# A change to a kernel

A Trainium2 kernel in raw Bass. Each change is traced through the code before it is run; then its result is given, and at the end why.

## The inputs

From the reference program:

~~~python
D_MODEL = 1024
BATCH = 1
SEQ = 256
DEPTH = 1
DEC_BATCH = 8
DEC_SEQ = 16
PAST_LEN = 128
CHUNK = 64
Q_BLOCK = 128
N_MEM = 256
H_R = 4
DK_R = 64
DV_R = 128
ROPE_BASE = 10000.0
H_F = 8
D_F = 64
H_M = 4
D_M = 128
N_BRANCH = 3
N_GROUPS = 4
E_PER_GROUP = 8
D_EXPERT = 256
TOP_K = 2
EPS = 1e-6
RQK_W = H_R * DK_R
RV_W = H_R * DV_R
FOX_W = H_F * D_F
MEM_W = H_M * D_M
GATE_W = N_BRANCH * D_MODEL
SPLIT_SIZES = (RQK_W, RQK_W, RV_W, RV_W, FOX_W, FOX_W, FOX_W, H_F, MEM_W, GATE_W)
SPLIT_POINTS = tuple(sum(SPLIT_SIZES[:i + 1]) for i in range(len(SPLIT_SIZES) - 1))
N_IN = sum(SPLIT_SIZES)
kernel_name = 'hybrid_retention_fox_hmoe_stream_step'
F32 = jnp.float32
~~~

The reference program's inputs, by name, type and shape:

~~~text
x_prompt: float32 [1, 256, 1024]
x_sample: float32 [8, 16, 1024]
state_ret: float32 [1, 8, 4, 64, 128]
cache_fox_k: float32 [1, 8, 128, 8, 64]
cache_fox_v: float32 [1, 8, 128, 8, 64]
cache_fox_logf: float32 [1, 8, 128, 8]
cache_mem_k: float32 [1, 8, 256, 4, 128]
cache_mem_v: float32 [1, 8, 256, 4, 128]
mem_prompt: float32 [1, 256, 1024]
g_norm1: float32 [1, 1024]
w_in: float32 [1, 1024, 6664]
b_forget: float32 [1, 8]
g_fox_q: float32 [1, 64]
g_fox_k: float32 [1, 64]
g_mem_q: float32 [1, 128]
g_mem_in: float32 [1, 1024]
w_mem_kv: float32 [1, 1024, 1024]
g_mem_k: float32 [1, 128]
g_ret_out: float32 [1, 128]
w_br_ret: float32 [1, 512, 1024]
w_br_fox: float32 [1, 512, 1024]
w_br_mem: float32 [1, 512, 1024]
w_out: float32 [1, 1024, 1024]
g_norm2: float32 [1, 1024]
w_route_group: float32 [1, 1024, 4]
b_route_group: float32 [1, 4]
w_route_expert: float32 [1, 1024, 32]
b_route_expert: float32 [1, 32]
w_exp_gate: float32 [1, 4, 8, 1024, 256]
w_exp_up: float32 [1, 4, 8, 1024, 256]
w_exp_down: float32 [1, 4, 8, 256, 1024]
~~~

## The kernel

This version passes the check below. Parts that the changes do not touch are left out, as marked.

~~~python
from contextlib import ExitStack
import numpy as np
import concourse.bass as bass
from concourse import mybir
ALU = mybir.AluOpType
ACT = mybir.ActivationFunctionType
F32 = mybir.dt.float32
F32R = mybir.dt.float32r
AX = mybir.AxisListType.X
P = 128
D = 1024
KT = D // P
T = 3
TOK = T * P
SEQ, NB, NI, PAST, NMEM = 256, 8, 16, 128, 256
HR, HF, HM = 4, 8, 4
NG, NE, DE = 4, 8, 256
EPS = 1e-6
BIG = 1e30
GRAN = 2 * 512
CHUNKS = ([("mem", 8, 2)] * 2 + [("in", 8, 3)] * 7 + [("gate", 8, 3)] * 6 + [("br", 4, 3)] * 6 + [("out", 8, 3)] * 2)
C_MK, C_MV, C_RQK, C_RV, C_RG, C_FQ, C_FK, C_MQ, C_FV = range(9)
C_GATE, C_BR, C_OUT = 9, 15, 21
FIRST = [sum(c[1] // 2 for c in CHUNKS[:i]) for i in range(len(CHUNKS) + 1)]
NGRAN = FIRST[-1]
RAW_SLOTS, PART_SLOTS, PIECES = 4, 3, 18
CONST = {}
_at = 0
for _name, _n in (("ident", P), ("upper", P), ("ones", P), ("ownbatch", P), ("maskwin", 240), ("upper_in_batch", P),
                  ("zeros_causal", 256), ("cos", T * 32), ("sin", T * 32), ("decay_s", HR * P), ("kdec", T * HR),
                  ("inbatch", NB), ("headsum", P), ("onehead", HF), ("rowsel", NB * HF), ("pick", NI), ("rev4", T * 4), ("rev8", T * 8)):
    CONST[_name] = (_at, _n)
    _at += _n
N_CONST = _at
CONST2 = {}
_at = 0
for _name, _n in (("before", P), ("iota1", 512), ("slot", 4), ("token_row", T), ("first_slot", T * 36), ("caps", T * 36)):
    CONST2[_name] = (_at, _n)
    _at += _n
N_CONST2 = _at
CAP = P // 2
NR = NG * NE + NG
PAIRS = NG * NE // 2
QUADS = NG * NE // 4
GAIN = {}
_at = 0
for _name, _n in (("fox_q", 64), ("fox_k", 64), ("mem_q", 128), ("mem_k", 128), ("ret", 128), ("forget", 8), ("route", 36)):
    GAIN[_name] = (_at, _n)
    _at += _n
N_GAIN = _at
def schedule():
    s = []
    ahead = 2
    for g in range(ahead + 1):
        s += [("prep_mem", 2 * g), ("prep_mem", 2 * g + 1), ("split", g)]
    s += [("prep_mem", 6), ("prep_mem", 7)]
    split = ahead + 1
    prep = {1: [("prep_x", k) for k in range(3)], 2: [("prep_x", k) for k in range(3, 6)], 3: [("prep_x", 6), ("prep_x", 7), ("prep_ff",)], 9: [("norm1",)]}
    def granule(g):
        nonlocal split
        while split < min(g + 1 + ahead, NGRAN):
            s.append(("split", split))
            split += 1
        s.append(("k", g))
        s.extend(prep.get(g, []))
    for c in range(C_GATE):
        for g in range(FIRST[c], FIRST[c + 1]):
            granule(g)
            if g == FIRST[C_RQK] + 2:
                s += [("evac", C_MK), ("post", C_MK), ("evac", C_MV), ("post", C_MV)]
            elif g == FIRST[c] and c > C_RQK:
                s += [("evac", c - 1), ("post", c - 1)]
            if g == FIRST[C_FV] + 1:
                s.append(("forget",))
            if g == FIRST[C_FV] + 2:
                s.append(("forget_turn",))
    s.append(("evac", C_GATE - 1))
    s.append(("post", C_GATE - 1))
    pairs = [[("foxp", hp * 2 + hl, t) for hl in range(2)] for t in range(2) for hp in range(4)]
    pairs += [[("memp", h, t) for t in range(2)] for h in range(HM)]
    units = pairs[0] + pairs[1]
    for j, pair in enumerate(pairs[2:]):
        units += [("foxs", j, 0)] * (j < NB) + pair
    early = len(units)
    units += [("mems", bp, 0) for bp in range(NB // 2)]
    gates = iter(range(FIRST[C_GATE], FIRST[C_BR]))
    def gate(evacs=s):
        g = next(gates)
        granule(g)
        if g + 1 in FIRST:
            evacs.append(("evac", chunk_at[g]))
    chunk_at = [c for c in range(len(CHUNKS)) for _ in range(FIRST[c], FIRST[c + 1])]
    for i in range(20):
        s.append(("turn", i))
        if i in (4, 11, 19):
            gate()
    s.append(("decay_sums",))
    gate()
    s += [("ret_s", 0), ("ret_s", 1), ("decay_query",)]
    gate()
    s += [("ret_o", 0), ("ret_s", 2), ("ret_o", 1), ("ret_s", 3)]
    gate()
    s += [("ret_o", 2), ("ret_o", 3)]
    gate()
    s.append(("ret_norm",))
    gate()
    s += [("ret_t", h) for h in range(HR)]
    gate()
    s.append(("ret_state",))
    gate()
    def opened(i):
        s.append(("unit_S", i))
    def turned(i, two):
        s.append(("unit_p", i))
    def values(i, two):
        s.extend(("unit_v", i + x) for x in range(1 + two))
    def pair(i, before, row):
        opened(i)
        if before is not None:
            turned(before, True)
        if row is not None:
            s.append(("unit_o", row))
        s.extend(("unit_s", i + x) for x in range(2))
        s.extend(("unit_w", i + x) for x in range(2))
        gate()
        if before is not None:
            values(before, True)
    pair(0, None, None)
    pair(2, 0, None)
    foxs = [i for i, u in enumerate(units) if u[0] == "foxs"]
    for j, i in enumerate(foxs):
        opened(i)
        turned(i - 2, True)
        if j:
            s.append(("unit_o", i - 3))
        s += [("unit_s", i), ("unit_w", i)]
        if j in (3, 7):
            gate()
        g = next(gates)
        granule(g)
        values(i - 2, True)
        opened(i + 1)
        turned(i, False)
        s.extend(("unit_s", i + 1 + x) for x in range(2))
        s.extend(("unit_w", i + 1 + x) for x in range(2))
        s.append(("k2", g))
        if g + 1 in FIRST:
            s.append(("evac", chunk_at[g]))
        values(i, False)
        if 1 <= j < 5:
            s.append(("parts", j - 1))
    n = early
    assert foxs[-1] == n - 7
    pair(n - 4, n - 6, n - 7)
    pair(n - 2, n - 4, None)
    s += [("parts", 4), ("parts", 5)]
    assert next(gates, None) is None
    def merge(g):
        s.append(("merge", chunk_at[g]))
    r = FIRST[C_BR]
    s += [("mem_caches",), ("unit_p", n - 2), ("parts", 6), ("parts", 7), ("gates", 0)]
    granule(r)
    s += [("unit_v", n - 2), ("unit_v", n - 1), ("gates", 1)]
    granule(r + 1)
    merge(r + 1)
    s += [("gates", 2), ("gates", 3), ("gates", 4), ("gates", 5), ("unit_S", n), ("unit_s", n)]
    granule(r + 2)
    s += [("unit_w", n), ("unit_S", n + 1), ("unit_s", n + 1)]
    granule(r + 3)
    merge(r + 3)
    s += [("unit_p", n), ("unit_w", n + 1), ("unit_S", n + 2), ("unit_s", n + 2), ("unit_v", n)]
    granule(r + 4)
    s += [("unit_o", n), ("unit_p", n + 1), ("unit_w", n + 2), ("unit_S", n + 3), ("unit_s", n + 3), ("unit_v", n + 1)]
    granule(r + 5)
    s += [("unit_w", n + 3)]
    merge(r + 5)
    s += [("unit_o", n + 1), ("unit_p", n + 2), ("unit_v", n + 2), ("unit_p", n + 3), ("unit_o", n + 2), ("unit_v", n + 3), ("unit_o", n + 3)]
    s += [("attention_done",)] + [("parts", j) for j in range(8, 12)]
    c = C_BR + 4
    granule(FIRST[c] - 2)
    granule(FIRST[c] - 1)
    s.append(("merge", c - 1))
    granule(FIRST[c])
    granule(FIRST[c] + 1)
    s.append(("merge", c))
    granule(FIRST[c + 1])
    s.append(("turn_merged", 0))
    granule(FIRST[c + 1] + 1)
    s.append(("merge", c + 1))
    a, b = FIRST[C_OUT], FIRST[C_OUT + 1]
    granule(a)
    granule(a + 1)
    s.append(("turn_merged", 1))
    granule(a + 2)
    granule(a + 3)
    s.append(("residual", 0))
    granule(b)
    s.append(("squares2", 0))
    granule(b + 1)
    s.append(("turn_x2", 0))
    granule(b + 2)
    s += [("x_parts", 0), ("logits", 0)]
    granule(b + 3)
    s += [("residual", 1), ("squares2", 1), ("turn_x2", 1), ("norm2",), ("logits", 1), ("x_parts", 1), ("route",)]
    return s, units
def moe_schedule():
    s = []
    held = {}
    def plain(what, a, j=0):
        s.append((what, a, j, None, None))
    def step(what, a, j, bank):
        s.append((what, a, j, bank, held.get(bank)))
        held[bank] = (what, a, j)
    plain("pick_group", 0)
    plain("best", 0, 0)
    plain("info", 0)
    plain("best", 0, 1)
    step("compact", 0, 0, 0)
    step("compact", 0, 1, 1)
    s.append(("compact_low", 0, 0, 0, None))
    plain("slots", 0)
    plain("info", 1)
    plain("pick_half", 0, 0)
    s.append(("compact_low", 0, 1, 1, None))
    for j in range(2):
        step("gather_half", 0, j, 5 + j)
    plain("pick_half", 0, 1)
    plain("weights", 0)
    for p in range(PAIRS):
        g, pl = divmod(p, 4)
        more = g + 1 < NG
        step("gu", p, 0, 2 + p % 2)
        if p == 0:
            plain("info", 2)
            for j in range(2):
                step("gather_half", 1, j, 5 + j)
            step("rows", 0, 0, 7)
        plain("slot_weight", p)
        if pl == 0:
            plain("pick", 2 * g + 1)
            if more:
                plain("pick_group", g + 1)
        plain("gu_rest", p)
        if p:
            plain("y_out", p - 1)
            plain("back", p - 1)
        if pl == 2 and more:
            plain("split_rows", g + 1)
        plain("silu", p)
        plain("h", p)
        ring = [7, 2 + (p + 1) % 2]
        def ring_step(what, a, j):
            step(what, a, j, ring[0])
            ring.reverse()
        gathers = pl < 2 or more
        if gathers:
            q = 2 * g + 1 + pl // 2
            outs = []
# ... lines 259 to 290 left out
def program(nc, io):
    steps, units = schedule()
    moe = moe_schedule()
    NU = len(units)
    ctx = ExitStack()
    with ctx:
        base = (nc.sbuf_base + 31) // 32 * 32
        def at(name, shape, offset, dt=F32):
            return nc.alloc_sbuf_tensor_at(name, shape, dt, offset=base + offset)
        def sem(name):
            return ctx.enter_context(nc.semaphore(name))
        KB = 1024
# ... lines 303 to 319 left out
        def cst(name):
            a, n = CONST[name]
            return const[:, a:a + n]
        def gn(name):
            a, n = GAIN[name]
            return gain[:, a:a + n]
        used = [0]
        def sm(n):
            a = used[0]
            used[0] += n
            assert used[0] <= 560
            return small[:, a:a + n]
# ... lines 332 to 374 left out
        NF_ROWS = P
# ... lines 376 to 414 left out
        NRT = 1344
# ... lines 416 to 439 left out
        def cst2(name):
            a, n = CONST2[name]
            return const2[:, a:a + n]
        x2_kept = nc.dram_tensor("x2_kept", [P, T, D], F32, kind="Internal").ap()
        ps = ctx.enter_context(nc.psum_tensor("banks", [P, 8, 512], F32))
# ... lines 445 to 452 left out
        u_s, u_max, u_exp, u_p, u_T, u_Te, u_v, u_oe = (sem(n) for n in ("u_s", "u_max", "u_exp", "u_p", "u_T", "u_Te", "u_v", "u_oe"))
# ... lines 454 to 475 left out
            def __init__(self, eng, s):
                self.eng, self.s, self.n = eng, s, 0
            def __call__(self, ins):
                self.n += 1
                ins.then_inc(self.s, 1)
                self.eng.wait_ge(self.s, self.n)
        I32 = mybir.dt.int32
        def piece_of(e, part):
            return 6 * (e // 2) + 2 * part + e % 2
        def second_in(c):
            return (mem_or_second_k if c % 6 // 2 == 1 else mem_or_second_v)[c % 2]
        def wait_second(pe, c):
            pe.wait_ge(second_in(c), 80)
        def wait_piece(pe, c):
            pe.wait_ge(piece_in[c % PIECES], 16 * (c // PIECES + 1 + (c >= PIECES and c % PIECES < 2)))
        def rsqrt(dve, chain, out, x, n):
            tmp = newton[:, 0:n]
            chain(dve.tensor_scalar(tmp.bitcast(I32), x.bitcast(I32), 1, None, ALU.logical_shift_right))
            chain(dve.tensor_scalar(out.bitcast(I32), tmp.bitcast(I32), -1.0, float(0x5F3759DF), ALU.mult, ALU.add))
            for step in range(3):
                chain(dve.tensor_tensor(tmp, out, out, ALU.mult))
                chain(dve.scalar_tensor_tensor(tmp, tmp, -0.5, x, ALU.mult, ALU.mult))
                ins = dve.scalar_tensor_tensor(out, tmp, 1.5, out, ALU.add, ALU.mult)
                if step < 2:
                    chain(ins)
            return ins
        def bank_of(c, t):
            if c < C_GATE:
                return ((0, 1), (2, 3), (4, 5, 6), (7, 0, 1), (2, 3, 4), (5, 6, 7), (0, 1, 2), (3, 4, 5), (0, 1, 2))[c][t]
            if c < C_BR + 4:
                return t
            return 3 * ((c - C_BR + 1) % 2) + t
        def last_user(c, t):
            for b in range(c - 1, -1, -1):
                for u in range(CHUNKS[b][2]):
                    if bank_of(b, u) == bank_of(c, t):
                        return b, u
            return None
        def wait_bank(pe, c, t):
            if last_user(c, t) is None:
                return
            b, u = last_user(c, t)
            if b >= C_BR:
                pe.wait_ge(br_mul, 3 * (b - C_BR) + u + 1)
            elif u == CHUNKS[b][2] - 1:
                pe.wait_ge(acc_evac, b + 1)
            else:
                pe.wait_ge(tile_evac[u], b + 1 if u == 0 else b - 1)
        chunk_of = [c for c in range(len(CHUNKS)) for _ in range(FIRST[c], FIRST[c + 1])]
        Z_OF = {C_FQ: 0, C_FK: 1, C_RV: 2, C_RG: 3, C_RQK: 4, C_FV: 5, C_MQ: 6}
        GATE_SLOT = [0, 1, 6, 4, 2, 3]
        TURN_BANK = [6, 7, 6, 7, 6, 7, 3, 4]
        LOGITS = 5
        RET_O, RET_T = (6, 7, 5, 3), (4, 6, 7, 5)
        MERGED_BANK = (6, 7, 3, 4, 6, 7, 0, 1)
        turns = [(name, j) for name in ("rqk", "fq", "fk", "mq", "mk") for j in range(4)]
        GAMMA_N = [float((1.0 - 2.0 ** (-5.0 - h)) ** NI) for h in range(HR)]
        SINGLE = [u[0] != "foxp" or u[1] % 2 == 1 for u in units]
        ROWED = [u[0] in ("foxs", "mems") for u in units]
        LAST_FOX = max(j for j, u in enumerate(units) if u[0] == "foxs")
        def group_of(i):
            return sum(SINGLE[:i])
        def row_unit(i):
            return sum(ROWED[:i])
        def last_of(i):
            return SINGLE[i]
        NGROUP = group_of(NU - 1) + 1
        rqk, rv, rg, fq, fk, fv, mq = (z[:, Z_OF[c], :, :] for c in (C_RQK, C_RV, C_RG, C_FQ, C_FK, C_FV, C_MQ))
        POSTED = {C_MK: 1, C_RQK: 2, C_RG: 3, C_FQ: 4, C_FK: 5, C_MQ: 6}
        NORMS = {C_MK: (mk[:, :, :], 8, P, "mem_k", 0), C_FQ: (fq, 24, 64, "fox_q", 1), C_FK: (fk, 24, 64, "fox_k", 2), C_MQ: (mq, 12, P, "mem_q", 3)}
        last_norm = [C_MK, C_FQ, C_FK, C_MQ]
        def fox_slot(b):
            return (3, 2, 0, 1)[b % 4]
        def doubled(i):
            return units[i][0] in ("foxp", "memp")
        def keys(i):
            return P if units[i][0] == "foxp" and units[i][2] == 0 else 256
        def turn_wait(eng, j):
            eng.wait_ge(odd_turned if j % 2 else even_turned, j // 2 + 1)
        def turn_out(eng, copy, i):
            name, j = turns[i]
            eng.wait_ge(turn_ready, i + 1)
            dst = {"rqk": rqkT, "fq": fqT, "fk": fkT, "mq": mqT, "mk": mkT}[name]
            n = NMEM if name == "mk" else TOK
            scale = {"fq": 64 ** -0.5, "mq": P ** -0.5}.get(name, 1.0)
            copy(dst[:, j, :], ps[:, 3 + i % 5, 0:n], scale).then_inc(odd_turned if i % 2 else even_turned, 1)
# ... lines 562 to 568 left out
        def R(n):
            a = rt_used[0]
            rt_used[0] += n
            return rt[:, a:a + n]
# ... lines 573 to 588 left out
        def v(a, n):
            return a.rearrange("p (t n) -> p t n", t=T) if n else a
        def wide(a, n):
            return a.unsqueeze(2).to_broadcast([P, T, n])
        def first_best(dve, chain, values, n, mx, tmp, tmp_mx, onehot, rev):
            chain(dve.tensor_reduce(mx, values, AX, ALU.max))
            chain(dve.tensor_tensor(v(tmp, n), values, wide(mx, n), ALU.is_equal))
            chain(dve.tensor_tensor(v(tmp, n), v(tmp, n), v(cst(rev), n), ALU.mult))
            chain(dve.tensor_reduce(tmp_mx, v(tmp, n), AX, ALU.max))
            chain(dve.tensor_tensor(v(onehot, n), v(tmp, n), wide(tmp_mx, n), ALU.is_equal))
        def route_group(dve, chain):
            dve.wait_ge(x2t_lg_ready, KT + 1)
            L = v(r_l, 36)
# ... lines 602 to 634 left out
        def route_slots(dve, chain):
            dve.wait_ge(rank_ready, 2)
            rank = v(ps[:, 6, 0:T * NR], NR)[:, :, 0:32]
            pos = v(r_pos, NR)[:, :, 0:32]
            chain(dve.tensor_tensor(pos, rank, v(cst2("first_slot"), NR)[:, :, 0:32], ALU.add))
            chain(dve.scalar_tensor_tensor(pos, rank, float(CAP), pos, ALU.is_lt, ALU.mult))
            x3 = r_x[:, 0:64 * T].rearrange("p (t r e) -> p t r e", t=T, r=2)
            chain(dve.tensor_tensor(x3, r_member[:, :, 0:2, 0:32], pos.unsqueeze(2).to_broadcast([P, T, 2, 32]), ALU.mult))
            slots = r_slots.rearrange("p (t r) -> p t r", t=T)[:, :, 0:2]
            chain(dve.tensor_reduce(slots, x3, AX, ALU.add))
            dve.tensor_copy(info_parts[:, :, 0:2, 0], slots).then_inc(info_in, 1)
            dve.tensor_scalar(v(r_keep, NR)[:, :, 0:32], rank, float(CAP), None, ALU.is_lt)
# ... lines 647 to 657 left out
            dve.tensor_tensor(info_parts[:, :, 2:4, 1], w, info_parts[:, :, 2:4, 0].bitcast(F32), ALU.subtract).then_inc(info_in, 1)
            chain(dve.tensor_scalar(r_full[0:1, :], r_full[0:1, :], float(CAP), None, ALU.is_gt))
            dve.scalar_tensor_tensor(overflow[0:1, 0:1], r_full_g[0:1, :], float(P), r_full[0:1, :], ALU.is_gt, ALU.max).then_inc(overflow_ready, 1)
        def overflow_weights(dve, chain):
            over = r_over.rearrange("p (t n) -> p t n", t=T)
            lost = r_x[:, 0:T]
            chain(dve.tensor_scalar(over, r_keep.rearrange("p (t n) -> p t n", t=T)[:, :, 0:32], -1.0, 1.0, ALU.mult, ALU.add))
            chain(dve.tensor_scalar(lost, r_slots.rearrange("p (t r) -> p t r", t=T)[:, :, 2], 0.0, None, ALU.is_equal))
            chain(dve.tensor_tensor(over, over, lost.unsqueeze(2).to_broadcast([P, T, NG * NE]), ALU.max))
            for r, r_wr in enumerate((r_w1, r_w2)):
                m_e = r_member[:, :, r, 0:32]
                chain(dve.tensor_tensor(m_e, m_e, over, ALU.mult))
                chain(dve.tensor_tensor(m_e, m_e, r_wr.unsqueeze(2).to_broadcast([P, T, NG * NE]), ALU.mult))
            chain(dve.tensor_tensor(over, r_member[:, :, 0, 0:32], r_member[:, :, 1, 0:32], ALU.add))
        def xs_of(p, k):
            if p < 2:
                return (xs_odd if k // 4 else xs_even), 2 * p + k // 2 % 2 + 1
            return (xs_odd if k // 2 % 2 else xs_even), 2 * (p // 2) + 2 + k // 4 + 1
        def rows_of(g):
            return g + 1
        def group_of_info(i):
            return max(i - 2, 0)
        def rows_fetched(g):
            return (g + 1) // 2 if g % 2 else g // 2
        def if_overflow(eng):
            eng.wait_ge(overflow_ready, 1)
            return eng.If(eng.value_load(overflow[0:1, 0:1], min_val=0, max_val=1))
        @block.sync
        def _(sp):
            def load(dst, src, s):
                sp.dma_start(dst, src).then_inc(s, 16)
            def granule(g):
                old = g - RAW_SLOTS
                if old >= 0:
                    sp.wait_ge(lo_ready, old + 2)
                load(raw[:, g % RAW_SLOTS, :], io["wstream"][g], raw_in[g % RAW_SLOTS])
            def load_piece(c):
                pair, part, e = c // 6, c % 6 // 2, 2 * (c // 6) + c % 2
                if c >= PIECES:
                    old = c - PIECES
                    sp.wait_ge((gu_half, gu_ready, dn_ready)[old % 6 // 2], old // 6 + (1 if old % 6 // 2 else 2))
                load(piece[c % PIECES][:, :], io["wexp"][e, :, 2048 * part:2048 * part + 2048], piece_in[c % PIECES])
            def load_half(c, half):
                part, e, old = c % 6 // 2, 2 * (c // 6) + c % 2, c - PIECES
                sp.wait_ge((gu_half, gu_ready, dn_ready)[old % 6 // 2], old // 6 + (1 if old % 6 // 2 else 2))
                src = io["wexp"][e, :, 2048 * part:2048 * part + 2048]
                dst, s = piece[c % PIECES], second_in(c) if half else piece_in[c % PIECES]
                if part == 1:
                    load(dst[:, 1024 * half:1024 * half + 1024], src[:, 1024 * half:1024 * half + 1024], s)
                else:
                    cols = slice(512 * half, 512 * half + 512)
                    load(dst[:, :].rearrange("p (f d) -> p f d", f=2)[:, :, cols], src.rearrange("p (f d) -> p f d", f=2)[:, :, cols], s)
            load(gk, io["gk"], s_memT[0])
            load(memT[:, 0:2, :], io["memT"][:, 0:2, :], s_memT[0])
            load(raw[:, 0, 0:512], io["wstream"][0, :, 0:512], raw_in[0])
            load(raw[:, 0, 512:1024], io["wstream"][0, :, 512:1024], second_half_in)
            load(memT[:, 2:8, :], io["memT"][:, 2:8, :], s_memT[1])
            for g in range(1, RAW_SLOTS):
                granule(g)
            load(xT[:, :, :], io["xT"], s_xT_ffw)
            load(ffw, io["ffw"], s_xT_ffw)
            for kind, *arg in steps:
                i = arg[0] if arg else 0
                if kind == "k" and i + RAW_SLOTS < NGRAN:
                    granule(i + RAW_SLOTS)
                    early = i - FIRST[C_BR + 3] + 1
                    if early == 5:
                        sp.wait_ge(br_add, 6)
                    if 1 <= early < 6:
                        load_piece(early)
                    elif early == 6:
                        load(x2[:, :, :], io["xtok"], s_x2)
                    if i == 3:
                        load(memtok[:, :, :], io["memtok"], s_memT[1])
                    elif i == 4:
                        load(xtok[:, :, :], io["xtok"], s_xtok_gain)
                        load(gain[:, :], io["gain"], s_xtok_gain)
                    elif i == 9:
                        load(const[:, :], io["const"], s_const_logc)
                        sp.wait_ge(act_lo, 2 * KT + 1)
                        load(logc, io["logc"], s_const_logc)
                elif kind == "post" and i == C_MV:
                    sp.wait_ge(gran_used, FIRST[2])
                    sp.wait_ge(ss_ready, 5)
                    sp.wait_ge(act_lo, 17)
                    load(qtab[:, :, :], io["qtab"], s_ret_in)
                    load(dtab[:, :, :], io["dtab"], s_ret_in)
                elif kind == "forget":
                    sp.wait_ge(ff_ready, 1)
                    load(state[:, :, :, :], io["state"], s_ret_in)
                elif kind == "mem_caches":
                    sp.wait_ge(gran_used, FIRST[C_BR])
                    for b in range(4):
                        load(memk[b][:, :], io["memc"][b, :, 0:1024], memk_in[b // 2])
                    for b in range(2):
                        load(memv[b][:, :], io["memc"][b, :, 1024:2048], memv_in[b // 2])
                elif kind == "unit_v" and units[i][0] == "foxs" and units[i][1] == NB - 1:
                    sp.wait_ge(u_v, i + 1)
                    for b in range(2, 4):
                        load(memv[b][:, :], io["memc"][b, :, 1024:2048], memv_in[b // 2])
                elif kind == "unit_v" and units[i][0] == "mems" and units[i][1] < 2:
                    a = units[i][1]
                    sp.wait_ge(u_v, i + 1)
                    for b in (2 * a + 4, 2 * a + 5):
                        load(memv[b % 4][:, :], io["memc"][b, :, 1024:2048], memv_in[b // 2 % 2])
                elif kind == "unit_s" and units[i][0] == "mems" and units[i][1] < 2:
                    a = units[i][1]
                    sp.wait_ge(u_s, i + 1)
                    for b in (2 * a + 4, 2 * a + 5):
                        load(memk[b % 4][:, :], io["memc"][b, :, 0:1024], memk_in[b // 2 % 2])
                elif kind == "attention_done":
                    sp.wait_ge(u_v, NU)
                    sp.wait_ge(br_add, 3)
                    load_piece(0)
                elif kind == "residual" and i == 0:
                    sp.wait_ge(mt_ready, 8)
                    for c in range(6, 12):
                        load_piece(c)
                    sp.wait_ge(x2_ready, T)
                    sp.dma_start(io["y"][:, :, 0:512], x2[:, :, 0:512]).then_inc(s_x2, 16)
                    sp.dma_start(x2_kept[:, :, 0:512], x2[:, :, 0:512]).then_inc(s_x2, 16)
                elif kind == "residual" and i == 1:
                    sp.wait_ge(x2_ready, 2 * T)
                    sp.dma_start(io["y"][:, :, 512:1024], x2[:, :, 512:1024]).then_inc(s_x2, 16)
                    sp.dma_start(x2_kept[:, :, 512:1024], x2[:, :, 512:1024]).then_inc(s_x2, 16)
                elif kind == "turn_merged" and i == 1:
                    sp.wait_ge(gran_used, FIRST[C_OUT])
                    load(wr[:, :, :], io["wr"], s_route_in)
                    load(const2[:, :], io["const2"], s_route_in)
            sp.wait_ge(gran_used, NGRAN)
            for c in range(12, 6 * PAIRS):
                if c == 15:
                    sp.wait_ge(s_x2, 80)
                    sp.wait_ge(compact_done, 2)
                if c in (PIECES, PIECES + 1):
                    if c == PIECES:
                        for half in range(2):
                            sp.wait_ge(gu_half, half + 1)
                            cols = slice(1024 * half, 1024 * half + 1024)
                            for b in (c, c + 1):
                                part, e = b % 6 // 2, 2 * (b // 6) + b % 2
                                load(piece[b % PIECES][:, cols], io["wexp"][e, :, 2048 * part + 1024 * half:2048 * part + 1024 * half + 1024], piece_in[b % PIECES])
                elif c < 6 * PAIRS - 4:
                    load_piece(c)
                elif c % 2 == 0:
                    for half in range(2):
                        for e2 in range(2):
                            load_half(c + e2, half)
            with if_overflow(sp):
                sp.wait_ge(dn_ready, PAIRS + 1)
                load(x2[:, :, :], x2_kept, s_x2)
                for b in range(2):
                    load(wgu_o[b][:, :], io["wexp"][b], ov_w[b])
                with sp.Fori(0, NG * NE // 2 - 1) as i:
                    for b in range(2):
                        sp.wait_ge(ov_down, 12 * i + 6 * b + 6)
                        load(wgu_o[b][:, :], io["wexp"][bass.ds(2 * i + b + 2, 1)].rearrange("a p c -> p (a c)"), ov_w[b])
                sp.wait_ge(s_y, 16 * NG + 16)
                load(ov_rows[:, :, :], io["y"], s_x2)
                sp.wait_ge(ov_acc, 6 * NG * NE + 1)
                sp.dma_start(io["y"], ov_y[:, :, :]).then_inc(s_x2, 16)
                sp.wait_ge(s_x2, 128)
            with sp.Else():
                pass
            sp.wait_ge(s_y, 16 * NG + 16)
        @block.scalar
        def _(act):
            for kind, *arg in steps:
                i = arg[0] if arg else 0
                if kind == "prep_mem":
                    act.wait_ge(s_memT[min(i // 2, 1)], 16 if i >= 2 else 32)
                    act.activation(memT_hi[:, i, :], memT[:, i, :], ACT.Copy, scale=gk[:, 8 + i:9 + i]).then_inc(act_hi, 1)
                elif kind == "prep_x":
                    act.wait_ge(s_xT_ffw, 32)
                    act.activation(hT_hi[:, i, :], xT[:, i, :], ACT.Copy, scale=gk[:, i:i + 1]).then_inc(act_hi, 1)
                elif kind == "prep_ff":
                    act.wait_ge(s_xT_ffw, 32)
                    act.activation(ffw_hi, ffw.rearrange("p (k n) -> p k n", n=8), ACT.Copy).then_inc(act_hi, 1)
                elif kind == "norm1":
# ... lines 837 to 840 left out
                    for t in range(T):
                        act.wait_ge(ss_ready, 1 + t)
                        act.activation(scratch[:, t % 2, :], xtok[:, t, :], ACT.Square, accum_out=ss[:, t:t + 1]).then_inc(ss_ready, 1)
                elif kind == "split":
                    act.wait_ge(raw_in[i % RAW_SLOTS], 16 * (i // RAW_SLOTS + 1))
                    if i >= PART_SLOTS:
# ... lines 847 to 851 left out
                    else:
                        act.activation(w_hi[:, i % PART_SLOTS, :], raw[:, i % RAW_SLOTS, :], ACT.Copy).then_inc(hi_ready, 1)
                elif kind == "evac":
                    act.wait_ge(rstd_ready, 1)
                    act.wait_ge(gran_used, FIRST[i + 1])
                    if i < C_RQK:
                        dst = (mk, mv)[i][:, :, :]
                    elif i < C_GATE:
                        dst = z[:, Z_OF[i], :, :]
                    else:
                        dst = z[:, GATE_SLOT[i - C_GATE], :, :]
                    if i == C_RQK:
                        act.wait_ge(act_lo, 17)
                    elif i == C_GATE:
                        act.wait_ge(turn_ready, 8)
                    elif i == C_GATE + 1:
                        act.wait_ge(turn_ready, 12)
                        act.wait_ge(s_fk_out, 16)
                    elif i == C_GATE + 2:
                        act.wait_ge(turn_ready, 16)
                    elif i >= C_GATE + 3:
                        act.wait_ge(st_ready, 2)
                        act.wait_ge(kmask_ready, 1)
# ... lines 875 to 915 left out
                elif kind == "unit_s":
# ... lines 917 to 921 left out
                    act.activation(p_sb[:, i % 2, 0:n], src, ACT.Exp, bias=nmax[:, i % 2:i % 2 + 1],
                                   accum_out=rsum[:, i % 2:i % 2 + 1]).then_inc(u_exp, 1)
                elif kind == "unit_p":
                    n, two = keys(i), doubled(i)
                    act.wait_ge(u_T, i + 1 + two)
# ... lines 927 to 929 left out
                    act.activation(pT[:, b0:b1, 0:n], ps[:, 5, :].rearrange("p (u n) -> p u n", u=2)[:, b0:b1, 0:n], ACT.Copy).then_inc(u_Te, 1 + two)
                elif kind == "unit_v" and last_of(i):
                    act.wait_ge(u_v, i + 1)
                    what, a, t = units[i]
# ... lines 934 to 939 left out
                    else:
                        act.activation(o_rows[:, i % 2, 0:n], o, ACT.Copy).then_inc(o_copied, 1)
                elif kind == "unit_o":
                    act.wait_ge(o_turned_back, row_unit(i) + 1)
                    what, a, t = units[i]
# ... lines 945 to 956 left out
                    ins.then_inc(u_oe, 1)
                elif kind == "parts":
                    if i < 4:
                        act.wait_ge(ret_te, HR)
# ... lines 961 to 966 left out
                elif kind == "gates":
                    act.wait_ge(acc_evac, C_BR)
                    act.activation(z[:, GATE_SLOT[i], :, :], z[:, GATE_SLOT[i], :, :], ACT.Sigmoid).then_inc(gate_ready, 1)
                elif kind == "turn_merged":
                    for j in range(4 * i, 4 * i + 4):
                        act.wait_ge(mt_ready, j + 1)
# ... lines 973 to 984 left out
                elif kind == "x_parts":
                    if i == 0:
                        act.activation(neg_ident[:, :], ident, ACT.Copy, scale=-1.0)
                        act.wait_ge(lo_ready, NGRAN)
                    act.wait_ge(x2_ready, T * i + T)
                    for t in range(T):
# ... lines 991 to 995 left out
            for what, a, j, bank, _ in moe:
# ... lines 997 to 1017 left out
                elif what == "gather" and j % 2 == 0:
                    act.wait_ge(gather_done, 4 * a + j + 1)
                    if a >= 2:
                        act.wait_ge(gu_ready, 2 * (a - 1))
                    for k2 in range(2):
                        k = 2 * j + k2
                        ins = act.activation(xs[:, a % 2, k, :], ps[:, bank, 256 * k2:256 * k2 + 256], ACT.Copy, scale=gk[:, 16 + k:17 + k])
                    ins.then_inc(xs_even, 1)
                elif what == "gather_half" and j == 0:
# ... lines 1027 to 1059 left out
        def _(dve):
            chain = Chain(dve, dve_step)
            for kind, *arg in steps:
# ... lines 1063 to 1074 left out
                elif kind == "norm1":
                    dve.wait_ge(ss_ready, 5)
                    chain(dve.tensor_scalar(ss, ss, 1.0 / D, EPS, ALU.mult, ALU.add))
                    rsqrt(dve, chain, rstd, ss, 5).then_inc(rstd_ready, 1)
                elif kind == "split":
                    if i >= PART_SLOTS:
                        dve.wait_ge(gran_used, i - PART_SLOTS + 1)
# ... lines 1082 to 1094 left out
                elif kind == "forget_turn":
# ... lines 1096 to 1099 left out
                    chain(ins)
                    dve.scalar_tensor_tensor(zneg, zf, -1.0, zf, ALU.mult, ALU.min).then_inc(zneg_ready, 1)
                    dve.wait_ge(ln_ready, 2)
                    dve.scalar_tensor_tensor(logf, zf, 0.0, zl, ALU.min, ALU.subtract).then_inc(logf_ready, 1)
                    dve.wait_ge(logf_ready, 1)
                    dve.tensor_copy(pick8.rearrange("p (r h) -> p r h", h=HF), logf[:, 16:24].unsqueeze(1).to_broadcast([P, NI, HF])).then_inc(logf_ready, 1)
# ... lines 1106 to 1177 left out
                elif kind == "merge":
                    c = i - C_BR
                    dve.wait_ge(gran_used, FIRST[i + 1])
                    dve.wait_ge(gate_ready, c + 1)
                    for t in range(T):
                        dve.tensor_tensor(z[:, GATE_SLOT[c], t, :], ps[:, bank_of(i, t), :], z[:, GATE_SLOT[c], t, :], ALU.mult).then_inc(br_mul, 1)
                    if c >= 2:
# ... lines 1185 to 1189 left out
                        for t in range(c >= 4, T):
                            dve.tensor_tensor(z[:, GATE_SLOT[c % 2], t, :], z[:, GATE_SLOT[c % 2], t, :], z[:, GATE_SLOT[c], t, :], ALU.add).then_inc(br_add, 1)
                elif kind == "parts":
                    dve.wait_ge(ot_hi, i + 1)
                    dve.tensor_tensor(oT_lo[:, i, :], oT[:, i, :], oT_hi[:, i, :].bitcast(F32), ALU.subtract).then_inc(ot_lo, 1)
                elif kind == "turn_merged":
                    for j in range(4 * i, 4 * i + 4):
                        dve.wait_ge(mt_hi, j + 1)
# ... lines 1198 to 1225 left out
            for what, a, j, bank, _ in moe:
# ... lines 1227 to 1285 left out
                elif what == "gather_out" and j % 2 == 1:
                    dve.wait_ge(gather_done, 4 * a + j + 1)
                    if a >= 2:
                        dve.wait_ge(gu_ready, 2 * (a - 1))
                    for k2 in range(2):
                        k = 2 * j + k2
                        ins = dve.tensor_scalar(xs[:, a % 2, k, :], ps[:, bank, 256 * k2:256 * k2 + 256], gk[:, 16 + k:17 + k], None, ALU.mult)
                    ins.then_inc(xs_odd, 1)
                elif what == "gu_rest" and a == 1:
# ... lines 1295 to 1345 left out
        def _(pool):
            chain = Chain(pool, pool_step)
            def store(dst, src, s):
                pool.dma_start(dst, src).then_inc(s, 16)
            pool.memset(nf_p[:, :].bitcast(F32), 0.0).then_inc(zeros_and_new, 1)
            for kind, *arg in steps:
# ... lines 1352 to 1423 left out
                elif kind == "unit_s" and i + 1 < NU:
# ... lines 1425 to 1439 left out
                    elif what == "mems":
# ... lines 1441 to 1448 left out
                        ins.then_inc(qb_tables_ready, 1)
                elif kind == "unit_v" and units[i][0] == "foxs" and units[i][1] + 4 < NB:
                    b = units[i][1] + 4
                    pool.wait_ge(u_v, i + 1)
                    store(foxc[fox_slot(b)][:, :], io["foxc"][b], foxc_in[fox_slot(b)])
                elif kind == "merge" and i >= C_BR + 4:
                    c = i - C_BR
                    pool.wait_ge(br_mul, 3 * c + 1)
                    pool.wait_ge(br_add, 3 * (c - 3))
# ... lines 1458 to 1461 left out
                    pool.tensor_copy(before_b[:, :], cst2("before"))
# ... lines 1463 to 1507 left out
        def _(pe):
            mm = nc.tensor.matmul
            def parts(out, xh, xl, wh, wl, start, stop):
                mm(out, xh, wh, start=start, stop=False, skip_group_check=True)
                mm(out, xh, wl, start=False, stop=False, skip_group_check=True)
                return mm(out, xl, wh, start=False, stop=stop, skip_group_check=True)
            def token_ranks(part, c0, n, out):
                kw = dict(skip_group_check=True)
                pe.wait_ge(taken_ready, part + 1)
                pe.wait_ge(qb_tables_ready, NB + NB // 2 + 1)
                for t in range(T):
                    for u in range(t + 1):
                        mm(ps[:, 6, out[t]:out[t] + n], before_b[:, :] if u == t else ones_b[:, :], taken_b[:, NR * u + c0:NR * u + c0 + n], start=u == 0, stop=u == t, **kw)
                for u in range(T):
                    ins = mm(ps[0:1, 7, c0:c0 + n], ones_b[:, 0:1], taken_b[:, NR * u + c0:NR * u + c0 + n], start=u == 0, stop=u == 2, **kw)
                ins.then_inc(rank_ready, 1)
            halved = {a[0] for k, *a in steps if k == "k2"}
            def second_low(t):
                pe.wait_ge(xhi_ready, T + t + 1)
                mm(ps[:, t, :], ident, x2[:, t, 512:1024], start=True, stop=False, skip_group_check=True)
                mm(ps[:, t, :], neg_ident[:, :], x_hi[1][t][:, :], start=False, stop=True, skip_group_check=True).then_inc(xlo_psum, 1)
            for kind, *arg in steps:
                i = arg[0] if arg else 0
                if kind in ("k", "k2"):
                    c = chunk_of[i]
                    what, kt, nt = CHUNKS[c]
                    if i == FIRST[c]:
                        if c == C_BR + 4:
                            pe.wait_ge(u_exp, NU)
                            pe.wait_ge(u_Te, NU)
                    if c in (0, C_RQK):
                        pe.wait_ge(act_lo, (KT if c else 0) + 2 * (i - FIRST[c]) + 2)
                    if what == "br":
                        pe.wait_ge(ot_lo, 4 * ((c - C_BR) // 2) + 2 * (i - FIRST[c]) + 2)
                    if what == "out":
                        pe.wait_ge(mt_evac, max(4 * (c - C_OUT) + 4, 2 * (i - FIRST[c]) + 2))
                    for kk in ((0,) if kind == "k" else (1,)) if i in halved else range(2):
# ... lines 1545 to 1548 left out
                        for t in range(nt):
# ... lines 1550 to 1553 left out
                            xh, xl = {"mem": (memT_hi, memT_lo), "br": (oT_hi, oT_lo), "out": (mT_hi, mT_lo)}.get(what, (hT_hi, hT_lo))
                            j = 4 * ((c - C_BR) // 2) + k if what == "br" else k
                            w = i % PART_SLOTS
                            ins = parts(acc, xh[:, j, tok], xl[:, j, tok], w_hi[:, w, cols], w_lo[:, w, cols], first, last)
                            if what == "out" and last and t < 2:
                                ins.then_inc(out_tile, 1)
                    if kind == "k2" or i not in halved:
                        ins.then_inc(gran_used, 1)
                elif kind == "forget":
# ... lines 1563 to 1576 left out
                elif kind == "turn":
                    name, j = turns[i]
                    if i == 0:
                        pe.wait_ge(s_const_logc, 32)
                        pe.wait_ge(acc_evac, C_GATE - 1)
                        pe.wait_ge(zneg_ready, 1)
                    pe.wait_ge(post_done, POSTED[{"rqk": C_RQK, "fq": C_FQ, "fk": C_FK, "mq": C_MQ, "mk": C_MK}[name]])
# ... lines 1584 to 1661 left out
                elif kind == "unit_S":
# ... lines 1663 to 1699 left out
                    ins.then_inc(u_s, 1)
                elif kind == "unit_p":
                    if i:
                        pe.wait_ge(u_Te, i)
                    for u in range(i, i + 1 + doubled(i)):
# ... lines 1705 to 1708 left out
                        ins.then_inc(u_T, 1)
                elif kind == "unit_v":
                    what, a, t = units[i]
                    nk = keys(i) // P
# ... lines 1713 to 1745 left out
                    ins.then_inc(u_v, 1)
                elif kind == "unit_o":
                    b0 = 6 + group_of(i) % 2
                    pe.wait_ge(o_copied, row_unit(i) + 1)
                    for j in range(2 if units[i][0] == "mems" else 1):
                        ins = nc.tensor.transpose(ps[:, b0, 256 + j * P:256 + (j + 1) * P], o_rows[:, i % 2, j * P:(j + 1) * P], ident)
                    ins.then_inc(o_turned_back, 1)
                elif kind == "turn_merged":
                    for j in range(4 * i, 4 * i + 4):
                        pe.wait_ge(br_add, 9 + 3 * i)
# ... lines 1756 to 1796 left out
            def unread_passes(n):
                for _ in range(n):
                    mm(ps[:, 2, :], pick_g[:, 0, :], x_hi[0][0][:, :], start=True, stop=True, **kw)
# ... lines 1800 to 1813 left out
            for what, a, j, b0, old in moe:
# ... lines 1815 to 1822 left out
                elif what == "info":
                    pe.wait_ge(info_in, min(a, 2) + 1)
                    pe.wait_ge(info_out, a)
                    pe.wait_ge(pick_group, group_of_info(a) + 1)
# ... lines 1827 to 1842 left out
                elif what == "gather_half":
                    pe.wait_ge(pick_ready, a + 1)
                    pe.wait_ge(xg_lo_ready, j + 1)
                    for k2 in range(4):
                        k = 4 * j + k2
                        for x in (xg_hi, xg_lo):
                            ins = mm(ps[:, b0, P * k2:P * k2 + P], x[:, k * P:(k + 1) * P], pick[:, P * a:P * a + P], start=x is xg_hi, stop=x is xg_lo, **kw)
                    ins.then_inc(gather_done, 1)
                elif what == "gather":
                    pe.wait_ge(pick_ready, a + 2)
                    pe.wait_ge(xg_lo_ready, 2 * (a // 2) + j // 2 + 1)
                    for k2 in range(2):
                        k = 2 * j + k2
                        for x in (xg_hi, xg_lo):
                            ins = mm(ps[:, b0, 256 * k2:256 * k2 + 256], x[:, k * P:(k + 1) * P], pick[:, :], start=x is xg_hi, stop=x is xg_lo, **kw)
                    ins.then_inc(gather_done, 1)
                elif what in ("gu", "gu_rest"):
# ... lines 1860 to 1876 left out
                elif what == "hT_out":
                    pe.wait_ge(h_ready, a + 1)
                    if a:
                        pe.wait_ge(hT_evac, a)
                    pe.wait_ge(info_out, min(NG + 2, (a + 3) // 4 + 3))
                    for f in range(2):
                        ins = nc.tensor.transpose(ps[:, 4, f * P:(f + 1) * P], act_h[:, f * P:(f + 1) * P], ident)
# ... lines 1884 to 1944 left out
def constants():
    a = np.zeros((P, N_CONST), np.float64)
    p = np.arange(P)
    def put(name, x):
        o, n = CONST[name]
        a[:, o:o + n] = x.reshape(P, n)
# ... lines 1951 to 1979 left out
    put("rev4", np.tile(4.0 - np.arange(4), (P, T)))
    put("rev8", np.tile(8.0 - np.arange(8), (P, T)))
# ... lines 1982 to 1990 left out
    for name, x in (("before", (p[None, :] > p[:, None]).astype(float)), ("iota1", np.tile(np.arange(512) + 1, (P, 1))),
                    ("slot", P * np.arange(4)[None, :] + p[:, None] + 1), ("token_row", T * p[:, None] + np.arange(T)[None, :] + 1),
                    ("first_slot", np.tile(first, (P, T))), ("caps", np.tile(caps, (P, T)))):
# ... lines 1994 to 1997 left out
OUTS = [("y", (P, T, D)), ("fox_k", (P, T, 512)), ("fox_v", (P, T, 512)), ("logf", (P, T * 8)), ("mem_k", (P, 2, 512)), ("mem_v", (P, 2, 512)),
        ("state_s", (P, 4, HR, P)), ("state_p", (P, 2, P))]
def kernel(**inputs):
# ... lines 2001 to 2006 left out
    def by_token(a, t):
        return c(a.reshape(t, P, -1).transpose(1, 0, 2))
    def turned(a):
        return c(a.reshape(-1, KT, P).transpose(2, 1, 0))
    def granules(w):
        k, n = w.shape
        return w.reshape(k // 256, 2, P, n // 512, 512).transpose(3, 0, 2, 1, 4).reshape(-1, P, GRAN)
    w = g["w_in"][0]
    sizes = [256, 256, 512, 512, 512, 512, 512, 8, 512, 3072]
    cut = np.cumsum([0] + sizes)
    parts = [w[:, cut[i]:cut[i + 1]] for i in range(10)]
    wff = parts[7]
    win = np.concatenate(parts[:6] + [parts[8], parts[6], parts[9]], axis=1)
    stream = [granules(g["w_mem_kv"][0]), granules(win), granules(g["w_br_ret"][0]), granules(g["w_br_fox"][0]), granules(g["w_br_mem"][0]),
              granules(g["w_out"][0])]
# ... lines 2022 to 2031 left out
    arrays = {
        "xT": turned(x), "xtok": by_token(x, T), "memT": turned(mem), "memtok": by_token(mem, 2), "gk": c(gk), "gain": c(np.tile(gain, (P, 1))),
        "const": const, "const2": const2, "dtab": dtab, "qtab": qtab, "ffw": c(wff.reshape(KT, P, 8).transpose(1, 0, 2).reshape(P, 64)),
        "logc": c(np.tile(g["cache_fox_logf"][0].transpose(1, 0, 2).reshape(P, 64), (1, 2))), "wstream": c(np.concatenate(stream)),
# ... lines 2036 to 2041 left out
    io = {k: nc.dram_tensor(f"in_{k}", v.shape, mybir.dt.from_np(v.dtype), kind="ExternalInput").ap() for k, v in arrays.items()}
    io.update({k: nc.dram_tensor(f"out_{k}", s, F32, kind="ExternalOutput").ap() for k, s in OUTS})
# ... lines 2044 to 2046 left out
    def rows(a):
        return a.transpose(1, 0, 2).reshape(a.shape[0] * a.shape[1], -1)
# ... lines 2049 to 2057 left out
~~~

## The check

Each version is built for the chip and then run in the instruction-level simulator with its race detector on. The run must end, and the outputs must be finite and agree with the reference within bounds. A version can fail by a data race, a semaphore race, a deadlock, NaN or inf, wrong values, a read of memory that it has not written, or a refusal by the build. The simulator fills memory that was never written with NaN and refuses most reads of bytes that still belong to an earlier tile. The race detector takes semaphore waits and drains, with what follows from them, as order. Queue order serves between TensorE's matmuls and transposes, except in the row-tile case below; on another engine it does not order a compute instruction's write after an earlier compute instruction's read, whatever the distance. It also counts as data races, when nothing orders them, two engines on one PSUM bank and 32-partition quadrant, reads included; two matmuls from different row tiles of one tiling mode into one bank and quadrant; and two Pool instructions in which different Q7 cores both read or both write the same 16 partitions, the cores being counted from each operand's start partition. A wait on an engine's compute instruction covers its earlier compute instructions. Most reads of SBUF or PSUM bytes last written under another tensor's name are refused, padding included.

## Change 1, to the kernel above

~~~diff
--- before.py
+++ after.py
@@ -56,16 +56,18 @@
     s += [("prep_mem", 6), ("prep_mem", 7)]
     split = ahead + 1
     prep = {1: [("prep_x", k) for k in range(3)], 2: [("prep_x", k) for k in range(3, 6)], 3: [("prep_x", 6), ("prep_x", 7), ("prep_ff",)], 9: [("norm1",)]}
-    def granule(g):
+    def splits(n):
         nonlocal split
-        while split < min(g + 1 + ahead, NGRAN):
+        while split < min(n, NGRAN):
             s.append(("split", split))
             split += 1
+    def granule(g, ahead=ahead):
+        splits(g + 1 + ahead)
         s.append(("k", g))
         s.extend(prep.get(g, []))
     for c in range(C_GATE):
         for g in range(FIRST[c], FIRST[c + 1]):
-            granule(g)
+            granule(g, 1 if g == FIRST[C_GATE] - 1 else ahead)
             if g == FIRST[C_RQK] + 2:
                 s += [("evac", C_MK), ("post", C_MK), ("evac", C_MV), ("post", C_MV)]
             elif g == FIRST[c] and c > C_RQK:
@@ -76,6 +78,7 @@
                 s.append(("forget_turn",))
     s.append(("evac", C_GATE - 1))
     s.append(("post", C_GATE - 1))
+    splits(FIRST[C_GATE] + 2)
     pairs = [[("foxp", hp * 2 + hl, t) for hl in range(2)] for t in range(2) for hp in range(4)]
     pairs += [[("memp", h, t) for t in range(2)] for h in range(HM)]
     units = pairs[0] + pairs[1]
@@ -84,16 +87,16 @@
     early = len(units)
     units += [("mems", bp, 0) for bp in range(NB // 2)]
     gates = iter(range(FIRST[C_GATE], FIRST[C_BR]))
-    def gate(evacs=s):
+    def gate(ahead=ahead):
         g = next(gates)
-        granule(g)
+        granule(g, ahead)
         if g + 1 in FIRST:
-            evacs.append(("evac", chunk_at[g]))
+            s.append(("evac", chunk_at[g]))
     chunk_at = [c for c in range(len(CHUNKS)) for _ in range(FIRST[c], FIRST[c + 1])]
     for i in range(20):
         s.append(("turn", i))
         if i in (4, 11, 19):
-            gate()
+            gate(1)
     s.append(("decay_sums",))
     gate()
     s += [("ret_s", 0), ("ret_s", 1), ("decay_query",)]
@@ -130,11 +133,13 @@
     foxs = [i for i, u in enumerate(units) if u[0] == "foxs"]
     for j, i in enumerate(foxs):
         opened(i)
+        if j == 3:
+            gate()
         turned(i - 2, True)
         if j:
             s.append(("unit_o", i - 3))
         s += [("unit_s", i), ("unit_w", i)]
-        if j in (3, 7):
+        if j == 7:
             gate()
         g = next(gates)
         granule(g)
@@ -161,12 +166,12 @@
     s += [("mem_caches",), ("unit_p", n - 2), ("parts", 6), ("parts", 7), ("gates", 0)]
     granule(r)
     s += [("unit_v", n - 2), ("unit_v", n - 1), ("gates", 1)]
-    granule(r + 1)
+    granule(r + 1, 1)
     merge(r + 1)
     s += [("gates", 2), ("gates", 3), ("gates", 4), ("gates", 5), ("unit_S", n), ("unit_s", n)]
     granule(r + 2)
     s += [("unit_w", n), ("unit_S", n + 1), ("unit_s", n + 1)]
-    granule(r + 3)
+    granule(r + 3, 1)
     merge(r + 3)
     s += [("unit_p", n), ("unit_w", n + 1), ("unit_S", n + 2), ("unit_s", n + 2), ("unit_v", n)]
     granule(r + 4)
@@ -174,11 +179,12 @@
     granule(r + 5)
     s += [("unit_w", n + 3)]
     merge(r + 5)
-    s += [("unit_o", n + 1), ("unit_p", n + 2), ("unit_v", n + 2), ("unit_p", n + 3), ("unit_o", n + 2), ("unit_v", n + 3), ("unit_o", n + 3)]
-    s += [("attention_done",)] + [("parts", j) for j in range(8, 12)]
+    s += [("unit_o", n + 1), ("unit_p", n + 2)]
+    granule(r + 6)
+    s += [("unit_v", n + 2), ("unit_p", n + 3), ("k2", r + 6), ("unit_o", n + 2), ("unit_v", n + 3)]
+    granule(r + 7)
+    s += [("unit_o", n + 3), ("attention_done",), ("k2", r + 7)] + [("parts", j) for j in range(8, 12)]
     c = C_BR + 4
-    granule(FIRST[c] - 2)
-    granule(FIRST[c] - 1)
     s.append(("merge", c - 1))
     granule(FIRST[c])
     granule(FIRST[c] + 1)
@@ -190,7 +196,7 @@
     a, b = FIRST[C_OUT], FIRST[C_OUT + 1]
     granule(a)
     granule(a + 1)
-    s.append(("turn_merged", 1))
+    s += [("turn_merged", 1), ("k2", a + 1)]
     granule(a + 2)
     granule(a + 3)
     s.append(("residual", 0))
~~~

### Trace

1. The hunks, in order.
 - `splits(n)` is factored out and `granule` gains `ahead`. Granule 35 uses ahead 1. This touches w_hi/w_lo slots and hi_ready/lo_ready.
 - `splits(FIRST[C_GATE] + 2)` follows the last input evac and post.
 - `gate(ahead)` now appends to `s`, and the turn gates use ahead 1.
 - At j == 3 the extra gate moves before `turned(i - 2, True)`. This moves granule work, an evac and a PE accumulation.
 - `granule(r + 1, 1)` and `granule(r + 3, 1)` delay splits.
 - Granules r+6 and r+7 move into the attention tail, are halved with `k2`, and their `k` steps stand before `attention_done`. This touches banks 0-2, gran_used, raw loads and expert piece loads.
 - Granule a+1 is halved around `turn_merged 1`.

2. Numbering. The memory chunks have 8 granules, input 28, gate 24, branch 12 and out 8. So FIRST[C_GATE]=36, FIRST[C_BR]=60, FIRST[C_BR+3]=66, FIRST[C_BR+4]=68, FIRST[C_OUT]=72 and NGRAN=80. Hence r+6=66, r+7=67 and a+1=73, and the removed `granule(FIRST[c] - 2)` and `granule(FIRST[c] - 1)` are the same 66 and 67. No granule is lost or doubled.

3. Can the delayed splits starve a k step? Before granule 35, split 36 is already emitted, so the narrower call adds nothing. `splits(38)` then emits 37. k36 with ahead 1 adds none, k37 adds 38, k38 adds 39, and k39 adds 40 and 41. Split 41 waits `gran_used >= 39`, which k38 provides. Its raw load is issued by SP at k37. Each split precedes its k step.

4. Branch splits: k60 emits up to 62, k61 adds none, and k62 adds 63 and 64. Split 64 waits gran_used 62, provided by k61. k63 adds none and k64 adds 65 and 66, the latter waiting gran_used 64, provided by k63. k65 adds 67 and waits for 65. Every count is produced by an earlier PE step.

5. Gate at j == 3. Gates used before it: 3 turn gates, 7 retention gates, 2 from the pairs, and 3 for j=0..2, making 15. The moved granule is 51, and 52 is in FIRST, so evac of chunk 12 follows at once. PE's order is unit_S, k51, unit_p, and ACT's is evac, unit_p. The evac waits gran_used 52, which needs k51; k51 precedes PE's unit_p and does not need ACT's later unit_p. `st_ready` and `kmask_ready` are also waited; the latter's producer is in left-out lines. `k2` 50 is emitted in j=2, so the count remains in order. The printed part forms no cycle.

6. Halved granules. `halved = {a[0] for k, *a in steps if k == "k2"}` now holds 66, 67 and 73. For them `k` runs kk=0 and `k2` runs kk=1, and only `k2` increments gran_used. Split 69 waits gran_used 67, and `("k2", r + 6)` precedes `granule(r + 7)`. Split 76 waits gran_used 74, and `k2` 73 precedes k74. ACT reaches split 69 after unit_v n+3; PE reaches k2 66 earlier than that. No deadlock appears.

7. Does the open accumulation collide with attention? Chunk C_BR+3 uses banks 0,1,2 by `if c < C_BR + 4: return t`. Its prior user is chunk C_BR+2, and `wait_bank` waits br_mul 7, 8 and 9 per tile, which merge(r+5) supplies. The printed unit lines use bank 5 for the transposed weights and 6/7 for the outputs. The ot_lo waits are 4+0+2=6 and 4+2+2=8, and parts 4..7 come earlier. The score banks are in left-out lines.

8. Granule 73: chunk C_OUT uses banks 3,4,5. `turn_merged 1` uses MERGED_BANK[4:8] = 6,7,0,1, which are disjoint. The mt_evac wait for it is max(4, 4)=4, met by turn_merged 0. This closes.

9. SP walks the same steps, so the k move also shifts its side effects. At kind `k`, `early = i - FIRST[C_BR + 3] + 1` is 1 for i=66 and 2 for i=67, and `if 1 <= early < 6: load_piece(early)` issues the 8 KiB-per-partition loads of pieces 1 and 2. `load_piece` itself waits only when `c >= PIECES` (18), so pieces 1 and 2 carry no wait. What orders them after the former owners of those bytes?

10. Formerly `attention_done` preceded k66 on SP, with `sp.wait_ge(u_v, NU)` and `sp.wait_ge(br_add, 3)`. Those two waits guarded piece 0 and, by SP's program order, pieces 1 to 4. Only piece 5 has its own addition, `sp.wait_ge(br_add, 6)`. Now k66 and k67 stand before `attention_done`, so pieces 1 and 2 escape both waits.

11. Could another SP wait imply them? At k66 SP first runs `granule(70)`: old=66, so lo_ready >= 68. At k67 it is lo_ready >= 69. Granule 0 arrives in two halves, so the printed `old + 2` reads as split 66 and split 67 done. Even one granule later, the second is split 68, emitted by granule 66 before unit_v n+2. DVE's split 68 waits gran_used 66, i.e. k65, which stands before the PE unit_v of n+2 and n+3. Nothing reaches u_v = NU. The last earlier SP attention wait is u_v for memory unit a=1, i.e. n+2. Split 66 and 67 also precede merge(r+5), the step that makes br_add 3.

12. Are those bytes still in use? The layout is in left-out lines, so the owner of pieces 1 and 2 cannot be named. The printed facts bear on it: 18 pieces of 8 KiB are 144 KiB, against about 208 KiB usable on trn2 per the Trainium skill's SBUF page. Four memk and four memv buffers of 4 KiB take 32 KiB, beside z (7 slots of 6 KiB), raw, w_hi and w_lo. The waits match such sharing: pieces 12 on wait gran_used NGRAN, pieces 6..11 wait mt_ready 8, and pieces 0..5 stood behind u_v NU and br_add. Six pieces, 48 KiB, are the region released by attention and the merges. The last units' unit_v reads memv and pT after k66, while the DMAs for pieces 1 and 2 may already write. The Trainium skill's DMA page gives ordering only through semaphore waits, and here none links unit_v n+2 or n+3 to these loads. Without the map, this is a strong inference, not a certainty.

13. Can the later piece loads go wrong? k68 to k70 follow `attention_done`, so pieces 3, 4 and 5 keep their guards, and x2 at k71 too. Piece_in counts stay one load per piece, so the swapped order of pieces 0, 1 and 2 is harmless for the counts.

14. Weighing. Split, gran_used, bank and k2 ordering all hold on the printed lines. The open fault is the early pair of piece loads, which loses `u_v >= NU` and `br_add >= 3`. The forecast is a data race between the SP loads of pieces 1/2 and last attention reads or merge accesses of the bytes beneath. A pass remains possible if those two pieces lie over memory freed earlier.

Verdict before the run: it fails with a data race (chance of passing: 32 in 100).

### Result

The version failed with a data race.

~~~text
RaceCondition: Single-core race (core 0)
WRITE(piece1_111) without proper synchronization with prior op WRITE(memv2_63) that updates mem_or_second_v1 to 48, but this WRITE only waited on mem_or_second_v1 >= 32. Both are SDMA packets (numbered per (queue, engine) ring, over the whole run, in the order their producers registered them): prior is packets on HWDGE queue of SP (qSPDynamicHW) engines 0,1,2,3,4,5,6,7,8,9,10,11,12,13,14,15 (#97 on engine 0); current is packets on HWDGE queue of SP (qSPDynamicHW) engines 0,1,2,3,4,5,6,7,8,9,10,11,12,13,14,15 (#101 on engine 0): same ring (engine 0), but no packet from #97 up to (not including) [cut]
Prior Instruction I-355 :  SP DMACopy wait:S[u_v]>=34 out=[dt.float32@memv2_63_set:[[1024, 128], [1, 1024]]] in=[dt.float32@in_memc_set+1573888:[[2048, 128], [1, 1024]]] queue=qSPDynamicHW mode=Copy oob_is_err=True cce_op=AluOpType.bypass single_packet=False ant_dge_precooked=True  update:S[mem_or_second_v1]+=16
Current Instruction I-361 :  SP DMACopy out=[dt.float32@piece1_111_set:[[2048, 128], [1, 2048]]] in=[dt.float32@in_wexp_set+786432:[[6144, 128], [1, 2048]]] queue=qSPDynamicHW mode=Copy oob_is_err=True cce_op=AluOpType.bypass single_packet=False ant_dge_precooked=True  update:S[piece_in1]+=16
~~~

## Trying a fix

Steps 9 to 12 found it: piece1_111 is the piece 1 load at k66, and memv2_63 the load issued behind u_v>=34, which only unit 35's values prove landed. Pieces 1 and 2 belong behind attention_done; pieces 3 and 4 also lost the order that split 68 gave after parts 11.

~~~diff
--- before.py
+++ after.py
@@ -730,5 +730,7 @@
                     if early == 5:
                         sp.wait_ge(br_add, 6)
-                    if 1 <= early < 6:
+                    if early == 3:
+                        sp.wait_ge(ot_lo, 12)
+                    if 3 <= early < 6:
                         load_piece(early)
                     elif early == 6:
@@ -775,5 +777,6 @@
                     sp.wait_ge(u_v, NU)
                     sp.wait_ge(br_add, 3)
-                    load_piece(0)
+                    for c in range(3):
+                        load_piece(c)
                 elif kind == "residual" and i == 0:
                     sp.wait_ge(mt_ready, 8)
~~~

Pieces 0, 1 and 2 now follow u_v at 36 and br_add at 3, as in the passing kernel. The wait for ot_lo at 12 before piece 3 restores what lo_ready at 70 implied; the parts it needs require no later SP load, so no cycle appears. Piece counts stay one each. The remaining risk is a second fault in left-out score banks or halved-step lines. Chance of passing: 83 in 100.

The patched version passed the check.

The run confirms that moving pieces 1 and 2 behind `attention_done` cures the reported race; the patched version was not run on a chip. The move of piece 2 and the `ot_lo` wait restore orders of the passing kernel; whether the bytes beneath pieces 2, 3 and 4 need them rests on left-out lines. The overlap of two loads with the attention tail is given up.

## Why change 1 failed

The rule, from the message and the Trainium skill's DMA page: sharing one queue does not by itself order a DMA's write after an earlier DMA's write; a wait that follows from the first one's completion semaphore does. Before the change, `sp.wait_ge(u_v, NU)` in `attention_done` gave it. A chip could be harmed too: the writes may land in either order, so the last unit may read expert weights, or piece 1 may be left overwritten (not run).

The trace in hindsight. The cause was reached: steps 9 to 11 decided it and hold. Step 12 guessed the overlap from sizes and waits, since the layout lies in left-out lines; the message settles it for piece 1 and memv2. The step expected DMA against late reads or merges, while the reported pair is two DMA writes. What lies beneath pieces 2, 3 and 4 stays unshown. Step 13 is too broad in saying that pieces 3, 4 and 5 keep their guards: pieces 3 and 4 kept the waits of `attention_done`, but lost the order after parts 8 to 11 that `lo_ready` at 70 had given, since split 68 now comes before those parts.

The score banks of step 7 and the `kmask_ready` producer of step 5 rested on left-out lines; the patched version keeps both orders and passes, which clears them in the simulator.

To carry over. When a shared step list is reordered, follow every engine that walks it: a load that relied on a wait made at another step loses its guard if it now comes before that step. Check each such DMA against the last load into and last read of the bytes it reuses.
